# A change to a kernel

A Trainium2 kernel in raw Bass. Each change is traced through the code before it is run; then its result is given, and at the end why.

## The inputs

From the reference program:

~~~python
D_MODEL = 1024
BATCH = 1
SEQ = 256
DEPTH = 2
GLA_HEADS = 4
GLA_DK = 64
GLA_DV = 128
GLA_KEY = GLA_HEADS * GLA_DK
GLA_VAL = GLA_HEADS * GLA_DV
GATE_RANK = 16
GATE_NORMALIZER = 16.0
CHUNK = 64
CONV_CH = 512
CONV_WIDTH = 31
MIX_WIDTH = GLA_VAL + CONV_CH
IN_COLS = 2 * GLA_KEY + 2 * GLA_VAL + GATE_RANK + 2 * CONV_CH
D_FF = 2816
N_EXPERTS = 8
TOP_K = 2
N_DENSE = (DEPTH + 1) // 2
N_MOE = DEPTH // 2
EPS = 1e-6
kernel_name = "hybrid_gla_conformer_moe_trunk"
_drawn_inputs = setup_inputs
def setup_inputs(seed: int = 0) -> dict:
    key = jax.random.key(seed)
    ks = jax.random.split(key, 24)
    f32 = jnp.float32
    nrm = lambda k, s, sc: jax.random.normal(k, s, f32) * sc
    D = D_MODEL
    return {
        "x": jax.random.normal(ks[0], (BATCH, SEQ, D), f32),
        "ln1_w": 1.0 + nrm(ks[1], (DEPTH, D), 0.02),
        "w_in": nrm(ks[2], (DEPTH, D, IN_COLS), D ** -0.5),
        "w_gate_up": nrm(ks[3], (DEPTH, GATE_RANK, GLA_KEY), GATE_RANK ** -0.5),
        "b_gate": nrm(ks[4], (DEPTH, GLA_KEY), 0.1),
        "gla_norm_w": 1.0 + nrm(ks[5], (DEPTH, GLA_DV), 0.02),
        "conv_w": nrm(ks[6], (DEPTH, CONV_WIDTH, CONV_CH), CONV_WIDTH ** -0.5),
        "conv_b": nrm(ks[7], (DEPTH, CONV_CH), 0.02),
        "cn_w": 1.0 + nrm(ks[8], (DEPTH, CONV_CH), 0.02),
        "cn_b": nrm(ks[9], (DEPTH, CONV_CH), 0.02),
        "w_out": nrm(ks[10], (DEPTH, MIX_WIDTH, D), MIX_WIDTH ** -0.5),
        "ln2_w": 1.0 + nrm(ks[11], (DEPTH, D), 0.02),
        "wd_gate": nrm(ks[12], (N_DENSE, D, D_FF), D ** -0.5),
        "wd_up": nrm(ks[13], (N_DENSE, D, D_FF), D ** -0.5),
        "wd_down": nrm(ks[14], (N_DENSE, D_FF, D), D_FF ** -0.5),
        "w_router": nrm(ks[15], (N_MOE, D, N_EXPERTS), D ** -0.5),
        "we_gate": nrm(ks[16], (N_MOE, N_EXPERTS, D, D_FF), D ** -0.5),
        "we_up": nrm(ks[17], (N_MOE, N_EXPERTS, D, D_FF), D ** -0.5),
        "we_down": nrm(ks[18], (N_MOE, N_EXPERTS, D_FF, D), D_FF ** -0.5),
        "final_norm_w": 1.0 + nrm(ks[19], (D,), 0.02),
    }
def setup_inputs(seed=0):
    import zlib
    import numpy as np
    out = dict(_drawn_inputs(seed))
    spreads = {}
    factors = {}
    for name, (base, spread) in spreads.items():
        noise = np.random.default_rng([zlib.crc32(name.encode()), seed]).standard_normal(out[name].shape)
        drawn = base * np.exp(spread * noise) if base else spread * noise
        out[name] = __import__('jax').numpy.asarray(drawn.astype(out[name].dtype))
    for name, factor in factors.items():
        out[name] = (out[name] * factor).astype(out[name].dtype)
    return out
~~~

## The kernel

This version passes the check below. Parts that the changes do not touch are left out, as marked.

~~~python
from contextlib import ExitStack
import concourse.bass as bass
from concourse import mybir
F32 = mybir.dt.float32
F32R = mybir.dt.float32r
I32 = mybir.dt.int32
U8 = mybir.dt.uint8
ALU = mybir.AluOpType
ACT = mybir.ActivationFunctionType
AX = mybir.AxisListType.X
P = 128
UNIT = 2048
# ... lines 13 to 17 left out
def trunk(nc, x, ln1_w, w_in, w_gate_up, b_gate, gla_norm_w, conv_w, conv_b, cn_w, cn_b, w_out,
          ln2_w, wd_gate, wd_up, wd_down, w_router, we_gate, we_up, we_down, final_norm_w, out):
    _, T, D = x.shape
# ... lines 21 to 26 left out
    DK = KEY // HEADS
    FF = wd_gate.shape[2]
    NE = w_router.shape[2]
    TT, KD, CT, KT = T // P, D // P, CH // P, KEY // P
    HALF = D // 2
# ... lines 32 to 49 left out
    def used(n):
        for l in range(L):
            if BASE[l] <= n < BASE[l] + N_IN:
                return BASE[l] + DONE[l].index(ORDER[l][n - BASE[l]]) + 1
        return n + 1
# ... lines 55 to 64 left out
    at = {what: u for u, what in enumerate(plan)}
    LAST_UNITS = [at["gate", EC - 1, 0], at["up", EC - 1, 0]]
# ... lines 67 to 77 left out
    with ctx:
        def sem(name):
            return ctx.enter_context(nc.semaphore(name))
        def on(stack):
            return lambda name, shape, dt=F32: stack.enter_context(nc.sbuf_tensor(name, shape, dt))
# ... lines 83 to 118 left out
        s0 = ExitStack()
        sc = on(s0)
        sc("beside_h", [P, TT, D])
        tap_rows = sc("tap_rows", [P, L, P])
        pv_rows = sc("pv_rows", [P, P])
        gr_raw = sc("gr_raw", [P, L, KD, RANK])
        rt_raw = sc("rt_raw", [P, KD, NE])
        sc("beside_cu", [P, 2880])
        mask_f = sc("mask_f", [P, 8, P])
        s0.close()
        s1 = ExitStack()
        h = on(s1)("h", [P, TT, D])
        s1.close()
        s2 = ExitStack()
        sm = on(s2)
        qk = sm("qk", [P, 2, KT, T])
        o_sq = qk[:].rearrange("p a k t -> p (a k t)")
        qkE = [sm("qkE", [P, 2, KT, T])[:], lnw[:].rearrange("p (a k t) -> p a k t", a=2, k=KT)]
        og = qkE[0].rearrange("p a k t -> p (a k t)")
        Difs = sm("Difs", [P, 2, KT, T])
        cum = sm("cum", [P, KT, T])
        att = sm("att", [P, 2, 2 * TT, P])
        attx = sm("attx", [P, 2, 2, P])
        v = sm("v", [P, TT, VAL])
        PAD = TAPS - 1
        cu = sm("cu", [P, CT, PAD + T])
        c_sq = cu[:].rearrange("p c t -> p (c t)")[:, 0:CT * T]
        acc = sm("acc", [P, CT, T])
        c_rms = cum[:, 0, :]
        gr_t = Difs[0:RANK, 1, 0, :]
        cgate = acc[:, 2:4, :]
        diag = sm("diag", [P, DIAGS, P])
        o_ss = sm("o_ss", [P, TT * HEADS])
        xT = [Difs[:].rearrange("p a k t -> p (a k t)"), att[:].rearrange("p r a i -> p (r a i)")]
        s2.close()
        s3 = ExitStack()
        sd = on(s3)
        dg = sd("dg", [P, 512])
        dact = sd("dact", [P, 512])
        dT_hi = sd("dT_hi", [P, 2, 2, T], F32R)
        dT_lo = sd("dT_lo", [P, 2, 2, T], F32R)
        s3.close()
        s4 = ExitStack()
        se = on(s4)
        se("beside_h4", [P, TT, D])
        xg = se("xg", [P, D])
        xs_hi, y_hi = (t_hi[:].rearrange("p a b -> p (a b)")[:, D * k:D * (k + 1)] for k in range(2))
        xs_lo, y_lo = (t_lo[:].rearrange("p a b -> p (a b)")[:, D * k:D * (k + 1)] for k in range(2))
        xs_hi, xs_lo = (a.rearrange("p (k j) -> p k j", j=P) for a in (xs_hi, xs_lo))
        eg = se("eg", [P, 512])
        eact = se("eact", [P, 512])
        eT_hi = se("eT_hi", [P, 4, P], F32R)
        eT_lo = se("eT_lo", [P, 4, P], F32R)
        sel = se("sel", [P, TT, P])
        selT = se("selT", [P, T], F32R)
        cur = se("cur", [P, TT])
        mark = se("mark", [P, TT, 3])
        slot_gate = se("slot_gate", [P, 1])
        picked = se("picked", [P, 3])
        rows_at = se("rows_at", [P, 1], I32)
        token_row = se("token_row", [P, T])
        started = se("started", [P, 3])
        rout = se("rout", [P, 24, TT, NE])
        before = se("before", [P, P])
        slot_no = se("slot_no", [P, P])
        s4.close()
        YB = ctx.enter_context(nc.psum_tensor("YB", [P, 4, 512], F32))
        WBS = ctx.enter_context(nc.psum_tensor("WBS", [P, 4, 512], F32))
        WB = [WBS[:, i, :] for i in range(4)]
        last_up_ready = [sem(f"last_up_ready{i}") for i in range(2)]
        raw_ready = [sem(f"raw_ready{i}") for i in range(RAW)]
        x_ready = [sem(f"x_ready{t}") for t in range(TT)]
        first_lnw_ready, first_lnw_turned, first_lnw_columns, first_lnw_spread = (sem(s) for s in (
            "first_lnw_ready", "first_lnw_turned", "first_lnw_columns", "first_lnw_spread"))
        rows_ready, lnw_ready = sem("rows_ready"), sem("lnw_ready")
        gr_ready, small_ready = sem("gr_ready"), sem("small_ready")
        hi_ready, lo_ready, unit_used = sem("hi_ready"), sem("lo_ready"), sem("unit_used")
        first_half_hi, first_half_lo = sem("first_half_hi"), sem("first_half_lo")
        pool_step, consts_ready, turned_rows, params_ready = sem("pool_step"), sem("consts_ready"), sem("turned_rows"), sem("params_ready")
        small_hi, small_lo, router_ready = sem("small_hi"), sem("small_lo"), sem("router_ready")
        squared, rooted, inverted, normed = sem("squared"), sem("rooted"), sem("inverted"), sem("normed")
        h_turned, t_hi_ready, t_lo_ready = sem("h_turned"), sem("t_hi_ready"), sem("t_lo_ready")
        tile_done = sem("tile_done")
        added = sem("added")
        half_done, half_added, x_turned, xT_ready = sem("half_done"), sem("half_added"), sem("x_turned"), sem("xT_ready")
        gr_done, gr_copied, logit_done = (sem(s) for s in ("gr_done", "gr_copied", "logit_done"))
        cgate_ready, cu_ready, pads_ready = (sem(s) for s in ("cgate_ready", "cu_ready", "pads_ready"))
        diag_ready, diag_used = sem("diag_ready"), sem("diag_used")
        conv_step = [sem(f"conv_step{c}") for c in range(2)]
        pairs_ready, batch_ready, conv_done, conv_placed, conv_added = (sem(s) for s in (
            "pairs_ready", "batch_ready", "conv_done", "conv_placed", "conv_added"))
        gate_abs, gate_exp, gate_ln, gate_min, gate_sub, cum_ready = (sem(s) for s in ("gate_abs", "gate_exp", "gate_ln", "gate_min", "gate_sub", "cum_ready"))
        qk_ready, v_ready = sem("qk_ready"), sem("v_ready")
        dif_ready, decay_ready, qkE_ready, level_done, level_read = (sem(s) for s in (
            "dif_ready", "decay_ready", "qkE_ready", "level_done", "level_read"))
        coarse_read = sem("coarse_read")
        o_done, o_squared, o_summed, o_rooted, o_inverted, og_ready, o_gated, o_turned, mix_hi, mix_lo = (sem(s) for s in (
            "o_done", "o_squared", "o_summed", "o_rooted", "o_inverted", "og_ready", "o_gated", "o_turned", "mix_hi", "mix_lo"))
        c_summed, c_centred, c_squared, c_varied, c_rooted, c_inverted, c_scaled, c_silu, c_hi, c_lo = (sem(s) for s in (
            "c_summed", "c_centred", "c_squared", "c_varied", "c_rooted", "c_inverted", "c_scaled", "c_silu", "c_hi", "c_lo"))
        dgate_ready, dact_ready, dT_hi_ready, dT_lo_ready = (sem(s) for s in ("dgate_ready", "dact_ready", "dT_hi_ready", "dT_lo_ready"))
        counts_done, xs_half_ready, xs_lo_half_ready = sem("counts_done"), sem("xs_half_ready"), sem("xs_lo_half_ready")
        y_half_done, end_hi, end_lo, end_scaled, end_root = (sem(s) for s in ("y_half_done", "end_hi", "end_lo", "end_scaled", "end_root"))
        d_turned = sem("d_turned")
        logits_done, route_step, lead_exp, choice_ready, places_done, meta_ready, lead_ready = (sem(s) for s in (
            "logits_done", "route_step", "lead_exp", "choice_ready", "places_done", "meta_ready", "lead_ready"))
        cur_ready, sel_ready, gathered, xs_hi_ready, xs_lo_ready = (sem(s) for s in (
            "cur_ready", "sel_ready", "gathered", "xs_hi_ready", "xs_lo_ready"))
        picked_ready = sem("picked_ready")
        egate_ready, eact_ready, eT_done, eT_hi_ready, eT_lo_ready = (sem(s) for s in (
            "egate_ready", "eact_ready", "eT_done", "eT_hi_ready", "eT_lo_ready"))
        y_hi_ready, y_lo_ready, scattered, quad_added, selT_done, selT_ready = (sem(s) for s in (
            "y_hi_ready", "y_lo_ready", "scattered", "quad_added", "selT_done", "selT_ready"))
        out_stored = sem("out_stored")
        h_stored, rows_ready_at, xg_ready, xg_turned = sem("h_stored"), sem("rows_ready_at"), sem("xg_ready"), sem("xg_turned")
        rows_taken = sem("rows_taken")
        h_rows = nc.dram_tensor("h_rows", [T, D], F32, kind="Internal").ap()
        y_rows = nc.dram_tensor("y_rows", [1 + 2 * T, D], F32, kind="Internal").ap()
        STORED = NE - 1
        SUM_AT = [14, 16, 17, 18, 24, 26, 28, 29]
        TABLES_AT = [14, 16, 17, 18, 20]
        zeros_stored, y_stored, y_loaded, y_summed, dest_ready = (sem(s) for s in (
            "zeros_stored", "y_stored", "y_loaded", "y_summed", "dest_ready"))
        block = ctx.enter_context(nc.Block())
        LEVELS = [P, 64, 32, 16, 8, 4, 2, 1, 0]
        COARSE, FINE = 4, 5
        COARSE_READS = [2, 4, 8, 16]
        PV_BG, PV_CB, PV_CW, PV_CBB, PV_GN = 0, KT, KT + CT, KT + 2 * CT, KT + 3 * CT
        DVE_CONV = [(c, w) for w in range(TAPS) for c in (0, 1)]
        APART = 16
        PAIRS = TAPS - (APART - 1)
        PE_CONV = [(c, w) for c in (3, 2) for w in range(APART - 1, TAPS)]
        BY_SCALAR, BATCH = PAIRS, PAIRS // 2
        IN_BANK = {"V0": 0, "V1": 3, "CA0": 1, "CB0": 2, "CA1": 1, "CB1": 2, "G0": 0, "G1": 1}
        SUM_BANK, SQUARE_BANK = [0, 1], [2, 3]
        TURN_BANKS = [[0, 1, 2, 3], [0, 1, 1, 3], [0, 1, 1, 2], [0, 1, 2, 3]]
        def in_bank(name):
            return YB[:, 2 + "QK".index(name), :] if name in "QK" else WB[IN_BANK[name]]
        def turn_bank(j, q):
            return WB[TURN_BANKS[j][q]]
        def o_banks(k):
            return WBS[:, k:k + 2, :].rearrange("p a c -> p (a c)")
        def slot_use(n):
            return n % RAW, n // RAW + 1
        def ring(item):
            return RING if item is None or isinstance(item, int) else MOE_RING
        def tap_pairs(l):
            return gr_mem[:, 0, l, 0:4 * PAIRS].rearrange("p (b w c) -> p b w c", b=2, c=2)
        def ident64(l):
            return gr_mem[:, 1, l, 0:64]
        def pair_batch(n):
            return t_mem[:, n, HEADS * T:(HEADS + CT) * T].rearrange("p (w b j) -> p w b j", b=2, j=64)
        def hi_slot(n, item=None):
            return (n - MOE0 + (N_FF * item if isinstance(item, int) else 0)) % ring(item)
        wg_v = we_gate[0].rearrange("e (k p) f -> e p k f", p=P)
        wu_v = we_up[0].rearrange("e (k p) f -> e p k f", p=P)
        wd_v = we_down[0].rearrange("e (k p) n -> e p k n", p=P)
        @block.sync
        def _(sp):
            def small(l):
                sp.dma_start(tap_rows[0:TAPS * CT, l, :], conv_w[l].rearrange("w (c p) -> (w c) p", p=P)).then_inc(rows_ready, 16)
                for src, at0, k in ((b_gate, PV_BG, KT), (conv_b, PV_CB, CT), (cn_w, PV_CW, CT), (cn_b, PV_CBB, CT), (gla_norm_w, PV_GN, 1)):
                    r = l * NPV + at0
                    sp.dma_start(pv_rows[r:r + k, :], src[l].rearrange("(c p) -> c p", p=P)).then_inc(rows_ready, 16)
            for t in range(TT):
                sp.dma_start(X[:, t, :], x[0, P * t:P * (t + 1), :]).then_inc(x_ready[t], 16)
            def load(n, src, k):
                slot, _ = slot_use(n)
                if n >= RAW:
                    sp.wait_ge(unit_used, used(n - RAW))
# ... lines 289 to 315 left out
            def load_expert(e, item):
                for u, (what, c, part) in enumerate(plan):
                    slot, _ = slot_use(MOE0 + u)
                    sp.wait_ge(unit_used, item * N_FF + (MOE0 + u - RAW + 1))
                    if what == "down":
                        k0 = 4 * c + 2 * part
                        src, k = wd_v[e, :, k0:k0 + 2, :], 2
                    else:
                        w = wg_v if what == "gate" else wu_v
                        if u in LAST_UNITS:
                            ks = slice(4 * LAST_UNITS.index(u), 4 * LAST_UNITS.index(u) + 4)
# ... lines 327 to 332 left out
            sp.wait_ge(unit_used, used(MOE0 - RAW))
# ... lines 334 to 434 left out
        def _(act):
            def hi(n, item=None):
                slot, use = slot_use(n)
                if item is None:
                    act.wait_ge(raw_ready[slot], 16 * use)
                    if n >= RING:
                        act.wait_ge(unit_used, used(n - RING))
                else:
# ... lines 443 to 445 left out
                    act.wait_ge(unit_used, item * N_FF + (n - ring(item) + 1))
                act.activation(w_hi[:, hi_slot(n, item), :], raw[slot][:], ACT.Copy).then_inc(hi_ready, 1)
            preloads = []
            def preload(func):
                act.activation(idle[:, len(preloads):len(preloads) + 1], eps[:], func)
                preloads.append(func)
            def square(j, t, unread=None):
                act.activation(h[:, t, :] if unread is None else unread, X[:, t, :], ACT.Square, accum_out=ss[:, t:t + 1]).then_inc(squared, 1)
# ... lines 454 to 467 left out
            def after_unit(n):
                act.wait_ge(unit_used, used(n))
            def mixer(l):
# ... lines 471 to 483 left out
                def coarse(n):
# ... lines 485 to 488 left out
                    for r in range(2):
                        bank = YB[:, 2 * (n % 2) + r, :]
                        if n == 0:
                            act.activation(attx[:, r].rearrange("p a i -> p (a i)"), bank[:, 0:2 * P], ACT.Copy).then_inc(coarse_read, 1)
                            continue
                        for p0 in range(0, P, 2 * s):
                            act.activation(att[p0:p0 + s, r, :, p0 + s:p0 + 2 * s],
                                           bank.rearrange("p (a i) -> p a i", i=P)[p0:p0 + s, :, p0 + s:p0 + 2 * s],
# ... lines 497 to 583 left out
                for r in range(2):
                    rows = slice(64 * r, 64 * (r + 1))
                    for c in (2, 3):
                        act.activation(acc[rows, c, :], WB[2 + r][rows, T * (c - 2):T * (c - 1)], ACT.Identity,
                                       bias=pv[rows, l, PV_CB + c:PV_CB + c + 1]).then_inc(conv_placed, 1)
# ... lines 589 to 593 left out
                for t in range(TT):
                    tok = slice(P * t, P * (t + 1))
# ... lines 596 to 633 left out
            def dense_turn(c, n_free):
                if n_free is not None:
# ... lines 636 to 675 left out
            def expert(i, prev, stored=True):
                preload(ACT.Silu)
                for u in range(N_FF):
                    if u >= 2:
                        hi(MOE0 + u, i)
                    if u == 2 and prev is not None:
                        act.wait_ge(unit_used, i * N_FF + MOE0)
# ... lines 683 to 689 left out
                    if LAST_UP + 3 == u:
                        act.wait_ge(unit_used, i * N_FF + (MOE0 + LAST_UP + 1))
                        for g in range(2):
                            xs_half(g, i + 1)
                    for c in range(EC):
# ... lines 695 to 698 left out
                        if GATE_END[c] + LATER_BY[c] == u:
                            act.wait_ge(unit_used, i * N_FF + (MOE0 + GATE_END[c] + 1))
# ... lines 701 to 717 left out
            for half in range(2):
                if half:
                    act.wait_ge(unit_used, (last + 1) * N_FF + MOE0)
                else:
                    act.wait_ge(y_half_done, last + 1)
                act.activation(y_hi[:, HALF * half:HALF * (half + 1)], YB[:, half, :], ACT.Copy, scale=slot_gate[:]).then_inc(end_hi, 1)
# ... lines 724 to 729 left out
            act.activation(h[:, 1, HALF:], h[:, 1, HALF:], ACT.Copy, scale=rstd[:, 1:2]).then_inc(normed, 1)
        @block.vector
        def _(dve):
            def lo(n, item=None):
                slot, _ = slot_use(n)
                if item is None:
# ... lines 736 to 739 left out
            def normalize(j, t):
# ... lines 741 to 746 left out
                elif t == 0:
# ... lines 748 to 751 left out
            def turned(j, t):
                for g in range(2):
                    q = 2 * t + g
                    dst = (slice(None), slice(4 * g, 4 * g + 4), slice(P * t, P * (t + 1)))
# ... lines 756 to 770 left out
            def after_unit(n):
                dve.wait_ge(unit_used, used(n))
            def mixer(l):
# ... lines 774 to 779 left out
                def make_pairs():
                    low, high = tap_pairs(l)[0:64], tap_pairs(l)[64:P]
                    first, rest = taps[0:64, l], taps[64:P, l]
                    dve.memset(low[:, 1, 0, :], 0.0)
                    dve.memset(high[:, 0, 0, :], 0.0)
                    dve.tensor_copy(low[:, 0], first[:, APART - 1:TAPS, 2:4])
                    dve.tensor_copy(low[:, 1, 1:PAIRS], first[:, 0:PAIRS - 1, 2:4])
# ... lines 787 to 837 left out
                def level_read_out(n):
# ... lines 839 to 843 left out
                    bank = 2 * (n % 2)
                    dve.copy_predicated(att[:].rearrange("p r a i -> p (r a) i"), masks[:, n - 1:n, :].broadcast_to([P, 4 * TT, P]),
                                        YB[:, bank:bank + 2, :].rearrange("p r (a i) -> p (r a) i", i=P)).then_inc(level_read, 1)
                if l:
                    lo(b + 4)
# ... lines 849 to 861 left out
                if l == 0:
                    lo(b + 2)
                    lo(b + 3)
                    lo(b + 4)
                lo(b + 5)
# ... lines 867 to 885 left out
                lo(b + 6)
# ... lines 887 to 893 left out
                lo(b + 7)
                conv(18)
                lo(b + 8)
                decayed(2)
                differences(4)
                lo(b + 9)
# ... lines 900 to 903 left out
                lo(b + 10)
# ... lines 905 to 908 left out
                lo(b + 11)
# ... lines 910 to 923 left out
                lo(b + 12)
# ... lines 925 to 948 left out
                for r in range(2):
                    rows, others = slice(64 * r, 64 * (r + 1)), slice(64 * (1 - r), 64 * (2 - r))
                    dve.wait_ge(conv_placed, 4 * l + 2 * (r + 1))
                    part = acc[rows, 2:4, APART:T]
                    dve.tensor_tensor(part, part, WB[2 + r][others, :].rearrange("p (c t) -> p c t", c=2)[:, :, 0:T - APART],
                                      ALU.add).then_inc(conv_added, 1)
                lo(b + 13)
                for t in range(TT):
                    tok = slice(P * t, P * (t + 1))
# ... lines 958 to 960 left out
                lo(b + N_MIX)
                for t in range(TT):
                    tok = slice(P * t, P * (t + 1))
# ... lines 964 to 968 left out
                for t in range(TT):
                    tok = slice(P * t, P * (t + 1))
# ... lines 971 to 973 left out
                lo(b + N_MIX + 1)
# ... lines 975 to 979 left out
            for half, made, ready in ((0, first_half_hi, first_half_lo), (1, hi_ready, lo_ready)):
                part = slice(UNIT // 2 * half, UNIT // 2 * (half + 1))
# ... lines 982 to 987 left out
            lo(1)
# ... lines 989 to 991 left out
            lo(d0 + 2)
# ... lines 993 to 1005 left out
            for c in range(CHUNKS):
                while done < gate_at[c] + RING - d0:
                    lo(d0 + done)
                    done += 1
                if c == CHUNKS - 1:
                    lo(d0 + done)
# ... lines 1012 to 1014 left out
            while done < N_FF + 4:
                lo(d0 + done)
# ... lines 1017 to 1019 left out
            def x_turn(q):
                dve.wait_ge(x_turned, q + 1)
                dve.tensor_copy(xT[q // 2][:, HALF * (q % 2):HALF * (q % 2 + 1)], turn_bank(3, q)).then_inc(xT_ready, 1)
# ... lines 1023 to 1027 left out
            for half in range(2):
# ... lines 1029 to 1032 left out
                part = X[:, 1, HALF * half:HALF * (half + 1)]
# ... lines 1034 to 1042 left out
            eq, score, first, l2, second, comb, chosen, place, over, rank = (rout[:, k] for k in range(1, 11))
# ... lines 1044 to 1060 left out
            largest(lg, 0, first)
            step(dve.scalar_tensor_tensor(out=l2, in0=first, scalar=NEG, in1=lg, op0=ALU.mult, op1=ALU.add))
            largest(l2, 1, second)
            dve.tensor_tensor(chosen, first, second, ALU.add).then_inc(choice_ready, 1)
# ... lines 1065 to 1068 left out
            step(dve.scalar_tensor_tensor(out=place, in0=YB[:, 1, 0:TT * NE].rearrange("p (t e) -> p t e", t=TT), scalar=1.0,
                                          in1=chosen, op0=ALU.add, op1=ALU.mult))
            step(dve.tensor_scalar(place, place, -1.0, None, ALU.add))
            for t in range(TT):
                ins = dve.tensor_scalar(sel[:, t, :], slot_no[:], place[:, t, 0:1], None, ALU.is_equal)
# ... lines 1074 to 1080 left out
            step(dve.tensor_tensor(first, first, each(lead[:, :, 3:4]), ALU.mult))
            step(dve.tensor_tensor(second, second, each(lead[:, :, 4:5]), ALU.mult))
            step(dve.tensor_tensor(comb, first, second, ALU.add))
# ... lines 1084 to 1094 left out
            def take_picked(bank):
                dve.tensor_copy(picked[:], bank[:, 0:3]).then_inc(picked_ready, 1)
# ... lines 1097 to 1108 left out
            step(dve.tensor_copy(slot_of[:, 0:NE, :].rearrange("p e t -> p t e"), place))
# ... lines 1110 to 1114 left out
            def xs_part(count):
                for g, ready in enumerate((xs_half_ready, xs_hi_ready)):
                    half = slice(4 * g, 4 * g + 4)
# ... lines 1118 to 1120 left out
            def add_quad(r, count, bank):
                t, half = divmod(r, 2)
                dve.wait_ge(scattered, count)
                dve.wait_ge(quad_added, count)
                dst = X[:, t, HALF * half:HALF * (half + 1)]
                dve.tensor_tensor(dst, dst, bank, ALU.add).then_inc(quad_added, 1)
            for g, ready in enumerate((xs_half_ready, xs_hi_ready)):
                half = slice(4 * g, 4 * g + 4)
# ... lines 1129 to 1137 left out
            def sum_rows(piece):
                t, rank, half = piece // 4, piece // 2 % 2, piece % 2
                cs = slice(HALF * half, HALF * (half + 1))
# ... lines 1141 to 1148 left out
            def tables(part):
# ... lines 1150 to 1156 left out
                if part in (1, 2):
                    table, values = (slot_of, place) if part == 1 else (gate_of, comb)
# ... lines 1159 to 1170 left out
            def expert(i, prev, stored=True):
                for u in range(N_FF):
                    if u >= 2:
                        lo(MOE0 + u, i)
# ... lines 1175 to 1183 left out
                    for c in range(EC):
# ... lines 1185 to 1189 left out
                        if UP_END[c] + LATER_BY[c] == u:
                            dve.wait_ge(egate_ready, i * EC + (c + 1))
                            dve.wait_ge(unit_used, i * N_FF + (MOE0 + UP_END[c] + 1))
# ... lines 1193 to 1204 left out
            def next_two(i):
                for u in range(2):
                    lo(MOE0 + N_FF + u, i)
            for i in range(NE):
                if i == NE - 1:
                    dve.wait_ge(meta_ready, 1)
                    last = dve.value_load(meta[0:1, 0:1], min_val=NE - 1, max_val=ITEMS - 1)
                expert(i, i - 1 if i else None)
                if i < NE - 1:
                    next_two(i)
            with dve.If(last > NE - 1):
                with dve.Fori(NE - 1, last) as k:
                    next_two(k)
                    expert(k + 1, k, False)
            for half in range(2):
                cols = slice(HALF * half, HALF * (half + 1))
                dve.wait_ge(end_hi, half + 1)
                dve.scalar_tensor_tensor(out=y_lo[:, cols], in0=YB[:, half, :], scalar=slot_gate[:], in1=y_hi[:, cols].bitcast(F32),
                                         op0=ALU.mult, op1=ALU.subtract).then_inc(end_lo, 1)
            for n, r in enumerate((0, 1, 2, 3)):
                t, half = divmod(r, 2)
                dve.wait_ge(scattered, last * 4 + (n + 1 if n in (0, 3) else 3))
                dst = X[:, t, HALF * half:HALF * (half + 1)]
                dve.tensor_tensor(dst, dst, WB[r], ALU.add).then_inc(quad_added, 1)
            dve.wait_ge(quad_added, last * 4 + 5)
            dve.tensor_tensor(h[:, 1, HALF:], X[:, 1, HALF:], lnw[:, HALF:], ALU.mult).then_inc(end_scaled, 1)
            normalize(4, 0)
            dve.wait_ge(rooted, 5 * TT)
            dve.reciprocal(rstd[:, 1:2], rstd[:, 1:2]).then_inc(inverted, 1)
            dve.wait_ge(inverted, 5 * TT)
            dve.scalar_tensor_tensor(out=h[:, 1, 0:HALF], in0=X[:, 1, 0:HALF], scalar=rstd[:, 1:2], in1=lnw[:, 0:HALF],
                                     op0=ALU.mult, op1=ALU.mult).then_inc(normed, 1)
        @block.tensor
        def _(pe):
            def unit(n, item=None):
                if item is None:
                    pe.wait_ge(hi_ready, n + 1)
                    pe.wait_ge(lo_ready, n + 1)
                else:
                    pe.wait_ge(hi_ready, item * N_FF + (n + 1))
                    pe.wait_ge(lo_ready, item * N_FF + (n + 1))
                return w_hi[:, hi_slot(n, item), :], w_lo[n % RAW][:]
            def channels_unit(n, bank, between=None):
                hi, lo = (w.rearrange("p (k c) -> p k c", k=KD) for w in unit(n))
                for f in range(2):
                    dst = bank[:, T * f:T * (f + 1)]
                    if f and between is not None:
                        between()
                    for k in range(KD):
                        cols = slice(P * f, P * (f + 1))
                        pe.matmul(dst, lo[:, k, cols], t_hi[:, k, :], start=(k == 0), stop=False)
                        pe.matmul(dst, hi[:, k, cols], t_hi[:, k, :], start=False, stop=False)
                        ins = pe.matmul(dst, hi[:, k, cols], t_lo[:, k, :], start=False, stop=(k == KD - 1))
                ins.then_inc(unit_used, 1)
            def narrow(dst, small_hi_part, small_lo_part, j):
                for k in range(KD):
                    if k in (0, 4):
                        turned(j, 2 + k // 4)
                    pe.matmul(dst, small_lo_part[:, k, :], t_hi[:, k, :], start=(k == 0), stop=False)
                    pe.matmul(dst, small_hi_part[:, k, :], t_hi[:, k, :], start=False, stop=False)
                    ins = pe.matmul(dst, small_hi_part[:, k, :], t_lo[:, k, :], start=False, stop=(k == KD - 1))
                return ins
            def tokens_half(n, bank, t, j=None, within=None):
                if n == 0 and t == 0:
                    hi, lo = w_hi[:, hi_slot(0), :].rearrange("p (k c) -> p k c", k=KD), w_lo[0][:].rearrange("p (k c) -> p k c", k=KD)
                else:
                    hi, lo = (w.rearrange("p (k c) -> p k c", k=KD) for w in unit(n))
                dst = bank[:, 256 * t:256 * (t + 1)]
                for k in range(KD):
                    if n == 0 and t == 0 and k == 0:
                        pe.wait_ge(first_half_hi, 1)
                        pe.wait_ge(first_half_lo, 1)
                    if n == 0 and t == 0 and k == 4:
                        unit(n)
                    tok = slice(P * t, P * (t + 1))
                    if k == 5 and within is not None:
                        within()
                    if j is not None and k in (0, 4):
                        turned(j, 2 * t + k // 4)
                    pe.matmul(dst, t_hi[:, k, tok], hi[:, k, :], start=(k == 0), stop=False)
                    pe.matmul(dst, t_hi[:, k, tok], lo[:, k, :], start=False, stop=False)
                    ins = pe.matmul(dst, t_lo[:, k, tok], hi[:, k, :], start=False, stop=(k == KD - 1))
                if t == TT - 1:
                    ins.then_inc(unit_used, 1)
            def tokens_unit(n, bank):
                for t in range(TT):
                    tokens_half(n, bank, t)
            def down_half(n, a_hi, a_lo, k0, t, first=False, last=False, between=None):
                hi, lo = (w.rearrange("p (k c) -> p k c", k=2) for w in unit(n))
                tok = slice(P * t, P * (t + 1))
                for k in range(2):
                    if k and between is not None:
                        between()
                    for a, w, s, e in ((a_hi, hi, True, False), (a_hi, lo, False, False), (a_lo, hi, False, True)):
                        for half in range(2):
                            ins = pe.matmul(YB[:, 2 * t + half, :], a[:, k0 + k, tok], w[:, k, HALF * half:HALF * (half + 1)],
                                            start=(first and k == 0 and s), stop=(last and k == 1 and e))
                if t == TT - 1:
                    ins.then_inc(unit_used, 1)
                elif last:
# ... lines 1305 to 1310 stand in the diff
                        if between is not None and (k, t) == (1, 0):
                            between()
                        if late is not None and (k, t) == (1, 1):
                            late()
                        for a, w, s in ((a_hi, hi, True), (a_hi, lo, False), (a_lo, hi, False)):
                            for half in range(2):
                                ins = pe.matmul(YB[:, 2 * t + half, :], a[:, k0 + k, tok], w[:, k, HALF * half:HALF * (half + 1)],
                                                start=(first and k == 0 and s), stop=False)
                ins.then_inc(unit_used, 1)
            def last_two(j, n, parts):
                for i, (a_hi, a_lo, k0) in enumerate(parts):
                    if j == 2:
                        pe.wait_ge(dT_hi_ready, CHUNKS - 1 + i)
                        pe.wait_ge(dT_lo_ready, CHUNKS - 1 + i)
                    elif i == 0:
                        pe.wait_ge(c_hi, TT * (j // 2) + 1)
                        pe.wait_ge(c_lo, TT * (j // 2) + 1)
                    down_half(n + i, a_hi, a_lo, k0, 0, last=(i == 1))
                if j != 2:
                    pe.wait_ge(c_hi, TT * (j // 2) + 2)
                    pe.wait_ge(c_lo, TT * (j // 2) + 2)
                if j == 3:
                    down_half(n, *parts[0], 1, between=lambda: turn_x(0, range(2)))
                    down_last(n + 1, *parts[1])
                    return
                for i, (a_hi, a_lo, k0) in enumerate(parts):
                    down_half(n + i, a_hi, a_lo, k0, 1, last=(i == 1), between=(lambda: turn_h(j, 0)) if i else None)
            def down_last(n, a_hi, a_lo, k0):
                hi, lo = (w.rearrange("p (k c) -> p k c", k=2) for w in unit(n))
                for half in range(2):
                    if half:
                        logits(0, 0)
                        logits(0, 1)
                    for k in range(2):
                        for a, w in ((a_hi, hi), (a_hi, lo), (a_lo, hi)):
                            ins = pe.matmul(YB[:, 2 + half, :], a[:, k0 + k, P:T], w[:, k, HALF * half:HALF * (half + 1)],
                                            start=False, stop=(k == 1 and a is a_lo))
                    ins.then_inc([half_done, unit_used][half], 1)
            def turn_x(t, halves):
                for g in halves:
                    if t and g == 0:
                        pe.wait_ge(half_added, 1)
                    else:
                        pe.wait_ge(added, 2 * TT + t + 1)
                    for k in range(4):
                        c0 = P * (4 * g + k)
                        ins = pe.transpose(turn_bank(3, 2 * t + g)[:, P * k:P * (k + 1)], X[:, t, c0:c0 + P], ident[:])
                    ins.then_inc(x_turned, 1)
            def logits(t, g):
                if (t, g) == (0, 0):
                    pe.wait_ge(router_ready, 1)
                pe.wait_ge(xT_ready, 2 * t + g + 1)
                for k in range(4 * g, 4 * g + 4):
                    ins = pe.matmul(YB[:, 0, NE * t:NE * (t + 1)], xT[t][:, P * k:P * (k + 1)], rt[:, k, :],
                                    start=(k == 0), stop=(k == KD - 1))
                return ins
            def turn_h(j, t):
                pe.wait_ge(normed, TT * j + t + 1)
                for g in range(2):
                    q = 2 * t + g
                    if q == 2 and j:
                        pe.wait_ge(t_lo_ready, 4 * j + 2)
                    for k in range(4):
                        ins = pe.transpose(turn_bank(j, q)[:, P * k:P * (k + 1)], h[:, t, P * (4 * g + k):P * (4 * g + k + 1)], ident[:])
                    ins.then_inc(h_turned, 1)
            def turned(j, q):
                pe.wait_ge(t_hi_ready, 4 * j + q + 1)
                pe.wait_ge(t_lo_ready, 4 * j + q + 1)
            def mixer(l):
                b = BASE[l]
                def gate_logits():
                    pe.wait_ge(gr_copied, l + 1)
                    for k in range(KT):
                        ins = pe.matmul(YB[:, 1, T * k:T * (k + 1)], wgu[:, l, P * k:P * (k + 1)], gr_t, start=True, stop=True)
                    ins.then_inc(logit_done, 1)
                def channels(name, **more):
                    channels_unit(number_of(l, name), in_bank(name), **more)
                def tokens(name):
                    tokens_unit(number_of(l, name), in_bank(name))
                def tokens_tile(name, t, j=None, within=None):
                    tokens_half(number_of(l, name), in_bank(name), t, j, within)
                done = [0]
                def conv(count):
                    for c, w in PE_CONV[done[0]:done[0] + count]:
# ... lines 1395 to 1402 left out
                        for r in range(2):
                            rows = slice(64 * r, 64 * (r + 1))
                            ins = pe.matmul(WB[2 + r][:, T * (c - 2):T * (c - 1)], both[rows, :], cu[rows, c, w:w + T],
# ... lines 1406 to 1408 left out
                        elif n == len(PE_CONV) - 1:
                            ins.then_inc(conv_done, 1)
                        done[0] += 1
                def level(n):
# ... lines 1413 to 1419 left out
                    elif n >= 2:
                        pe.wait_ge(level_read, FINE * l + n - 1 - COARSE)
                    if n == 0:
                        pairs = [(hp, hp, slice(0, P), slice(P, T)) for hp in range(2)]
                    else:
                        pairs = [(2 * t + hp, hp, slice(P * t, P * (t + 1)), slice(P * t, P * (t + 1))) for t in range(TT) for hp in range(2)]
                    for place, hp, js, is_ in pairs:
                        for r in range(2):
                            rows = slice(DK * r, DK * (r + 1))
                            bank = YB[:, 2 * (n % 2) + r, :]
                            ins = pe.matmul(bank[:, P * place:P * (place + 1)], src[rows, 0, hp, js], src[rows, 1, hp, is_],
# ... lines 1431 to 1459 left out
                channels("CA0", between=gate_logits)
# ... lines 1461 to 1496 left out
                for hd in range(HEADS):
                    hp, r = divmod(hd, 2)
                    vs = slice(DV * hd, DV * (hd + 1))
# ... lines 1500 to 1524 left out
                down_unit(b + N_IN, t_hi, t_lo, 0, True, between=lambda: channel_sums([0, 1]), late=lambda: channel_sums([2, 3]))
# ... lines 1526 to 1586 left out
            def gather(g, bank):
                for k in range(4):
                    cs = slice(P * (4 * g + k), P * (4 * g + k + 1))
                    for t in range(TT):
                        ins = pe.matmul(bank[:, P * k:P * (k + 1)], h[:, t, cs], sel[:, t, :], start=(t == 0), stop=(t == TT - 1))
                ins.then_inc(gathered, 1)
            def scatter(r, bank):
                t, half = divmod(r, 2)
                cs = slice(HALF * half, HALF * (half + 1))
                tok = slice(P * t, P * (t + 1))
                pe.matmul(bank, selT[:, tok], y_hi[:, cs], start=True, stop=False)
                pe.matmul(bank, selT[:, tok], y_lo[:, cs], start=False, stop=True).then_inc(scattered, 1)
            def pick(bank):
                for t in range(TT):
                    ins = pe.matmul(bank[:, 0:3], sel[:, t, :], mark[:, t, :], start=(t == 0), stop=(t == TT - 1))
# ... lines 1602 to 1607 left out
            def expert(i, prev, stored=True):
                for u, (what, c, part) in enumerate(plan):
# ... lines 1610 to 1612 left out
                    hi, lo = unit(MOE0 + u, i)
                    if what != "down":
                        k0 = 4 * (LAST_UNITS.index(u) if u in LAST_UNITS else part)
                        hi, lo = (w.rearrange("p (k c) -> p k c", k=4) for w in (hi, lo))
                        bank = WB[(0 if what == "gate" or u in LAST_UNITS else 2) + c % 2]
                        for k in range(4):
                            start, stop = k0 + k == 0, k0 + k == KD - 1
                            pe.matmul(bank, xs_hi[:, k0 + k, :], hi[:, k, :], start=start, stop=False)
                            pe.matmul(bank, xs_hi[:, k0 + k, :], lo[:, k, :], start=False, stop=False)
                            ins = pe.matmul(bank, xs_lo[:, k0 + k, :], hi[:, k, :], start=False, stop=stop)
                    else:
# ... lines 1624 to 1626 left out
                        hi, lo = (w.rearrange("p (k c) -> p k c", k=2) for w in (hi, lo))
                        if u == N_FF - 1:
                            for half in range(2):
                                for k in range(2):
                                    for a, w in ((eT_hi, hi), (eT_hi, lo), (eT_lo, hi)):
                                        ins = pe.matmul(YB[:, half, :], a[:, k, :], w[:, k, HALF * half:HALF * (half + 1)],
                                                        start=False, stop=(k == 1 and a is eT_lo))
                                if half == 0:
                                    ins.then_inc(y_half_done, 1)
                        for k in range(2 if u < N_FF - 1 else 0):
                            f = 2 * part + k
                            first, last = c == 0 and f == 0, False
                            for a, w, s, e in ((eT_hi, hi, True, False), (eT_hi, lo, False, False), (eT_lo, hi, False, True)):
                                for half in range(2):
                                    ins = pe.matmul(YB[:, half, :], a[:, f, :], w[:, k, HALF * half:HALF * (half + 1)],
                                                    start=(first and s), stop=(last and e))
                    ins.then_inc(unit_used, 1)
# ... lines 1644 to 1684 left out
def kernel(**inputs):
# ... lines 1686 to 1690 left out
    for name in _INS:
        a = np.ascontiguousarray(inputs[name])
        arrays[f"in_{name}"] = a
        args.append(nc.dram_tensor(f"in_{name}", a.shape, mybir.dt.from_np(a.dtype), kind="ExternalInput").ap())
# ... lines 1695 to 1698 left out
~~~

## The check

Each version is built for the chip and then run in the instruction-level simulator with its race detector on. The run must end, and the outputs must be finite and agree with the reference within bounds. A version can fail by a data race, a semaphore race, a deadlock, NaN or inf, wrong values, a read of memory that it has not written, or a refusal by the build. The simulator fills memory that was never written with NaN and refuses most reads of bytes that still belong to an earlier tile.

## Change 1, to the kernel above

~~~diff
--- before.py
+++ after.py
@@ -1305,6 +1305,18 @@
                     ins.then_inc(tile_done, 1)
             def down_unit(n, a_hi, a_lo, k0, first, between=None, late=None):
                 hi, lo = (w.rearrange("p (k c) -> p k c", k=2) for w in unit(n))
+                if between is None and late is None:
+                    for place in range(2 * TT):
+                        for k in range(2):
+                            for a, w, s in ((a_hi, hi, True), (a_hi, lo, False), (a_lo, hi, False)):
+                                for r in range(2):
+                                    rows = slice(64 * r, 64 * (r + 1))
+                                    bank = (place + 2 * r) % (2 * TT)
+                                    t, half = divmod(bank, 2)
+                                    ins = pe.matmul(YB[:, bank, :], a[rows, k0 + k, P * t:P * (t + 1)], w[rows, k, HALF * half:HALF * (half + 1)],
+                                                    start=(first and place < 2 and k == 0 and s), stop=False)
+                    ins.then_inc(unit_used, 1)
+                    return
                 for k in range(2):
                     for t in range(TT):
                         tok = slice(P * t, P * (t + 1))
~~~

### Trace

1. The diff has one hunk, in `down_unit` on the PE queue. It adds a path taken when `between is None and late is None`. Each K=128 matmul becomes two K=64 matmuls, `rows` 0:64 and 64:128 of `a` and `w`, written to `YB[:, bank, :]` with `bank = (place + 2 * r) % (2 * TT)`. The `start` condition becomes `first and place < 2 and k == 0 and s`. One `unit_used` increment stays on the last matmul, then `return`.

2. Is the path reached? The one printed call, `down_unit(b + N_IN, t_hi, t_lo, 0, True, between=..., late=...)`, passes both hooks and keeps the old path. The other calls are left out. `last_two` handles two units only, and `first=True` is not passed there, so the dense layer needs an opening unit and middle units from another routine. Whether those calls pass hooks is not printed.

3. Shapes. TT = 256/128 = 2, HALF = 512, and four banks of `YB`. `a[rows, k0 + k, P*t:P*(t+1)]` is [64, 128], `w[rows, k, ...]` is [64, 512], and the output is [128, 512] fp32, one bank. Both operands start at partition 0 for r = 0 and at 64 for r = 1, so the row position matches both. The Trainium skill, "TensorE: Matmul & The Clock Gate", allows tile positions 0/32/64/96 when they match the operands' start partitions. The bytes read are the union the old path read, written by the same producers.

4. Banks by hand.
place 0: r0 → bank 0, r1 → bank 2.
place 1: r0 → 1, r1 → 3.
place 2: r0 → 2, r1 → 0.
place 3: r0 → 3, r1 → 1.
`divmod(bank, 2)` gives (t, half), which matches the old `YB[:, 2 * t + half, :]`. Every bank gets both row halves, both k and all three hi/lo products: 12 matmuls per bank, 48 in all. The sum is complete.

5. Start flags with `first` true. Place 0, k 0, s true: r0 starts bank 0 and r1 starts bank 2. Place 1 starts banks 1 and 3. These are the first writes to each bank in issue order. Places 2 and 3 have `place < 2` false and accumulate. With `first` false nothing starts. Each bank is cleared exactly once, so the arithmetic in program order equals the old path's.

6. Semaphores. `ins.then_inc(unit_used, 1)` sits on the last matmul (place 3, k 1, r1, bank 1), once per unit as before. The same TensorE page states that matmuls start and end in program order, so one increment on the last covers the earlier reads of `w_hi` and `w_lo`. The skipped loop held only the two hooks, both `None` here, so no wait is removed.

7. Neighbours within a place. Consecutive matmuls alternate row tile 0 and row tile 64 on banks two apart. The two that overlap most closely never share a bank.

8. Do different row tiles reach one bank with nothing between them? The Trainium skill, "PSUM — Partial Sum Buffer", states that different row tiles cannot access one bank at the same time, that software must synchronise them, and that two such writes into one bank × quadrant raise the collision. Sequence in bank 2: place 0 writes it from row tile 64, six times. Place 2 writes it from row tile 0. Bank 0: place 0 from row tile 0, place 2 from row tile 64. All outputs cover 128 partitions, so all four quadrants coincide.

9. What separates them? Between the last r1 write to bank 2 in place 0 and the first r0 write to bank 2 in place 2 stand the 12 matmuls of place 1. The new block has no `pe.wait_ge`, no drain and no increment before its end. Row tiles run concurrently, a few ns apart in start, so queue order alone is not a completion edge across them. The intervening matmuls make a real overlap less likely in time, but no semaphore orders the pair. The first unordered pair is place 2, k 0, r0 into bank 2; the next matmul repeats it in bank 0, and place 3 in banks 3 and 1.

10. Unit boundary. The next unit opens with `pe.wait_ge(hi_ready, ...)` and `pe.wait_ge(lo_ready, ...)`, which wait on ACT and DVE for unit n + 1 and are not shown to imply the end of unit n. The next unit that takes this path writes bank 0 from r0 in its place 0, after place 2 wrote it from r1: the same exposure again. The printed `conv` and `level` row-tile matmuls keep one bank per r (`WB[2 + r]`, `2 * (n % 2) + r`); the new block breaks that pairing.

11. Weighing. Shapes, coverage, start flags and counts close, so refusal, deadlock and wrong sums in program order are not expected. The open fault is the cross-row-tile write to one bank without a semaphore, present in every unit that takes the path. A pass would need the separation by place 1 to count as order, or the path to be unreached. The forecast is a PSUM bank conflict reported as a data race.

Verdict before the run: it fails with a data race (chance of passing: 40 in 100).

### Result

The version failed with a data race.

~~~text
PsumBankConflict: PSUM bank conflict (core 0): PE WRITE(YB) and the earlier PE WRITE(YB) both use PSUM bank 2, partitions 0-31, and nothing orders them: the earlier instruction is PE instruction #751 and engine PE is only synchronized with PE instructions through #725. PSUM collision: two Tensor Engine matmuls from different row tiles (stationary operands at SBUF partitions 64 and 0, tiling mode 64x128) write the same PSUM bank quadrant (partitions 0-127 and 0-127) without ordering. The PE array runs different row tiles of one tiling mode concurrently; on trn2 this is NRT error 1004 (PSUM_COLLISION) at 4 or more fp32 columns per matmul and silently wrong sums at 1-2 columns.
Prior Instruction I-6223 :  PE Matmult out=[dt.float32@YB_set+1024:[[2048, 128], [1, 512]]] in=[dt.float32r@w_hi_set+795648:[[12288, 64], [1, 512]], dt.float32r@t_lo_set+131968:[[2048, 64], [1, 128]]] start_tensor_calc=False stop_tensor_calc=False tile_size=(64, 128) tile_position=(64, 0) 
Current Instruction I-6236 :  PE Matmult out=[dt.float32@YB_set+1024:[[2048, 128], [1, 512]]] in=[dt.float32r@w_hi_set+8192:[[12288, 64], [1, 512]], dt.float32r@t_hi_set+640:[[2048, 64], [1, 128]]] start_tensor_calc=False stop_tensor_calc=False tile_size=(64, 128) tile_position=(0, 0) 
~~~

## Trying a fix

Steps 8 and 9 found it: I-6236 is place 2, r 0 into bank 2; I-6223, thirteen earlier, is place 0's last r 1. A repair must supply PE's completion edge there and remove step 10's unit-boundary exposure; alternating the bank order by unit does the latter.

~~~diff
--- before.py
+++ after.py
@@ -199,5 +199,5 @@
         squared, rooted, inverted, normed = sem("squared"), sem("rooted"), sem("inverted"), sem("normed")
         h_turned, t_hi_ready, t_lo_ready = sem("h_turned"), sem("t_hi_ready"), sem("t_lo_ready")
-        tile_done = sem("tile_done")
+        tile_done, place_done = sem("tile_done"), sem("place_done")
         added = sem("added")
         half_done, half_added, x_turned, xT_ready = sem("half_done"), sem("half_added"), sem("x_turned"), sem("xT_ready")
@@ -1304,16 +1304,23 @@
                 elif last:
                     ins.then_inc(tile_done, 1)
+            split_units = [0]
             def down_unit(n, a_hi, a_lo, k0, first, between=None, late=None):
                 hi, lo = (w.rearrange("p (k c) -> p k c", k=2) for w in unit(n))
                 if between is None and late is None:
+                    turn = split_units[0]
+                    split_units[0] += 1
                     for place in range(2 * TT):
+                        if place >= 2:
+                            pe.wait_ge(place_done, 2 * turn + place - 1)
                         for k in range(2):
                             for a, w, s in ((a_hi, hi, True), (a_hi, lo, False), (a_lo, hi, False)):
                                 for r in range(2):
                                     rows = slice(64 * r, 64 * (r + 1))
-                                    bank = (place + 2 * r) % (2 * TT)
+                                    bank = (place + 2 * (r + turn)) % (2 * TT)
                                     t, half = divmod(bank, 2)
                                     ins = pe.matmul(YB[:, bank, :], a[rows, k0 + k, P * t:P * (t + 1)], w[rows, k, HALF * half:HALF * (half + 1)],
                                                     start=(first and place < 2 and k == 0 and s), stop=False)
+                        if place < 2:
+                            ins.then_inc(place_done, 1)
                     ins.then_inc(unit_used, 1)
                     return
~~~

Places 2 and 3 now wait for places 0 and 1 before the row tiles swap banks. The next split unit starts with the pairing that the last one ended with, so its first writes need no wait. Starts still cover each bank once, and each unit adds two to the new semaphore. The risks are its count and the unprinted neighbours: a change to K=128 matmuls on the same banks must not count as a conflict. Chance of passing: 83 in 100.

The patched version passed the check.

The run confirms that the waits and the bank rotation together pass the check; the patched version was not run on a chip. It cures the fault: place 2 waits for place 0, place 3 for place 1, and `turn` keeps each bank's row tile across consecutive split units. Given up are the overlap at those two waits and the fixed bank order. No run tested the waits without the rotation, so the need for the rotation is not proven.

## Why change 1 failed

The rule comes from the message and from the Trainium skill, "PSUM — Partial Sum Buffer": different row tiles of one tiling mode writing one bank × quadrant need software synchronisation. Before the change the loop wrote the same banks with full 128-row matmuls, so there was no second row tile to order. The page gives error 1004 for colliding row tiles; whether two writes with 12 matmuls between them overlap on a chip was not tested.

The trace in hindsight. Steps 8 and 9 decided it and hold; step 9 named the reported pair. The counts of step 4 (12 per bank, 48 in all) hold too.

Step 2 left open whether the path is reached, because the other calls are left out. The message settles that it is reached, through a call with `t_hi` and `t_lo`. It also settles the doubt of step 11: the separation by place 1 does not count as order for the checker. Step 10's boundary conflict was not run on its own; the patched version removes the change of row tile there.

To carry over. When a matmul is split into row tiles that write shared PSUM banks, list the row tile of each write per bank and quadrant. At every change between row tiles of one tiling mode there, unit boundaries included, look for an explicit PE drain between the two writes, or a PE wait that follows, directly or through another engine, from an increment by a matmul at or after the earlier write.
